# A change to a kernel

A Trainium2 kernel in raw Bass. Each change is traced through the code before it is run; then its result is given, and at the end why.

## The inputs

From the reference program:

~~~python
D_MODEL = 1024
BATCH = 1
SEQ = 512
DEPTH = 2
N_MIXERS = 2
HEAD_DIM_A = 64
DIL_GROUPS = ((128, 1), (512, 4), (2048, 16))
HEADS_PER_GROUP_A = 6
N_HEADS_A = HEADS_PER_GROUP_A * len(DIL_GROUPS)
WIDTH_A = N_HEADS_A * HEAD_DIM_A
N_BUCKETS = 32
T5_MAX_DISTANCE = 1024
N_HEADS_B = 16
QK_NOPE_DIM = 64
QK_ROPE_DIM = 32
V_HEAD_DIM = 64
Q_LORA_RANK = 256
KV_LORA_RANK = 128
WIDTH_B = N_HEADS_B * V_HEAD_DIM
IN_B = Q_LORA_RANK + KV_LORA_RANK + QK_ROPE_DIM + WIDTH_B
ROPE_THETA = 10000.0
Q_BLOCK = 128
DEPTH_A = (DEPTH + N_MIXERS - 1) // N_MIXERS
DEPTH_B = DEPTH // N_MIXERS
DEEPNORM_ALPHA = (2.0 * DEPTH) ** 0.25
DEEPNORM_BETA = (8.0 * DEPTH) ** -0.25
LN_EPS = 1e-5
RMS_EPS = 1e-6
NEG_INF = -1e30
N_META = 16
D_RNN = D_MODEL
LRU_HEADS = 16
LRU_HEAD_DIM = D_RNN // LRU_HEADS
CONV_A = 4
LRU_C = 8.0
D_CONV = D_MODEL
CONV_B = 3
N_GROUPS = 4
EXPERTS_PER_GROUP = 8
N_EXPERTS = N_GROUPS * EXPERTS_PER_GROUP
TOP_K = 2
D_EXPERT = D_MODEL // 2
BLK = 128
def setup_inputs(seed=0):
    out = dict(first_inputs(seed))
    for name, value in second_inputs(seed + 1).items():
        if name != "x":
            out[name + "_2"] = value
    return out
def setup_inputs(seed=0):
    import zlib
    import numpy as np
    out = dict(_drawn_inputs(seed))
    spreads = {}
    factors = {'c': 2.848,
     'rel_bias': 8.0,
     'ada_b': 8.0,
     'a_w_in': 4.845,
     'a_w_out': 6.33,
     'b_w_in': 2.958,
     'b_q_norm': 8.0,
     'b_w_uq': 8.0,
     'b_kv_norm': 8.0,
     'b_w_out': 2.967,
     'lru_conv_b_2': 3.353,
     'lru_b_a_2': 41.419,
     'lru_b_i_2': 21.352,
     'moe_b_group_2': 5.532,
     'moe_b_expert_2': 17.858}
    for name, (base, spread) in spreads.items():
        noise = np.random.default_rng([zlib.crc32(name.encode()), seed]).standard_normal(out[name].shape)
        drawn = base * np.exp(spread * noise) if base else spread * noise
        out[name] = __import__('jax').numpy.asarray(drawn.astype(out[name].dtype))
    for name, factor in factors.items():
        out[name] = (out[name] * factor).astype(out[name].dtype)
    return out
~~~

## The kernel

This version passes the check below. Parts that the changes do not touch are left out, as marked.

~~~python
from collections import deque
from contextlib import ExitStack
import numpy as np
import concourse.bass as bass
from concourse import mybir
F32 = mybir.dt.float32
BF16 = mybir.dt.bfloat16
I32 = mybir.dt.int32
U32 = mybir.dt.uint32
ALU = mybir.AluOpType
ACT = mybir.ActivationFunctionType
AX = mybir.AxisListType
P = 128
D = 1024
DC = D // P
S = 512
NT = S // P
META = 16
TM = META + S
# ... lines 20 to 33 left out
SCALE_B = float(QW) ** -0.5
NE = 32
# ... lines 36 to 39 left out
CAP = 64
HEAVY = 7
FIXED = 2
NBS = NE + HEAVY
NPR = (NBS + 1) // 2
# ... lines 45 to 50 stand in the diff
RING = 6
# ... lines 52 to 65 left out
        step = dil // 4 if g == 2 else 1
# ... lines 67 to 106 left out
STREAM = plan_slabs()
TURN = {k: n for n, k in enumerate(STREAM)}
# ... lines 109 to 125 left out
SLOT, USE, PREV = place_slabs()
# ... lines 127 to 143 left out
BLOCKS = expert_blocks()
assert [c for _, c in BLOCKS] == [NBS - FIXED + i for i in range(FIXED)] + [c for g in range(HEAVY) for c in (
# ... lines 146 to 151 stand in the diff
    if hold:
        after[1:4] = [], [order[0]], [order[1], order[2]]
    return after
def with_router(out, l, order, hold=False):
# ... lines 156 to 210 left out
def build(nc, a, out):
    with ExitStack() as ctx:
        def sb(name, shape, dt=F32):
            return ctx.enter_context(nc.sbuf_tensor(name, shape, dt))
        def sem(name):
            return ctx.enter_context(nc.semaphore(name))
        ring = sb("ring", [P, RING * SLAB])
        arena = sb("arena", [P, 25600])
        lnp = sb("lnp", [P, 2, D])
        gate_b = arena[:, 5120:6144]
        ident = sb("ident", [P, P])
        ones = sb("ones", [P, P])
        before = sb("before", [P, P], BF16)
# ... lines 224 to 230 left out
        spec = sb("spec", [P, 64])
        eps_col = spec[:, 63:64]
# ... lines 233 to 247 left out
        gates = arena[:, 25584:25594].rearrange("p (k t) -> p k t", k=2)
        ps = ctx.enter_context(nc.psum_tensor("ps", [P, 8, 512], F32))
        def at(o, n):
            return arena[:, o:o + n]
        X = at(0, 5 * D).rearrange("p (t d) -> p t d", d=D)
        HT = at(6144, DC * TM).rearrange("p (c t) -> p c t", t=TM)
        R0 = 10368
        M0 = R0 + 1920
# ... lines 256 to 261 left out
        x_first = at(qkv_at[1], NT * D).rearrange("p (t d) -> p t d", d=D)
# ... lines 263 to 309 left out
        xe = [at(M0 + D * i, D) for i in range(2)]
        xeT = [at(M0 + 2048 + 1024 * i, 1024).rearrange("p (c t) -> p c t", t=P) for i in range(2)]
        zg = [at(M0 + 4096 + 256 * i, 256) for i in range(2)]
# ... lines 313 to 319 stand in the diff
        RT = M0 + 4224
# ... lines 321 to 336 left out
        place_i = at(25184 + 3 * NE, 20).bitcast(I32)
# ... lines 338 to 345 left out
        column_no = at(R0 + 14976, P)
# ... lines 347 to 354 left out
        relb = at(R0 + 3328, 18)
# ... lines 356 to 362 stand in the diff
        bvec = dram("bias_vectors", [HPG, 3, 512])
        x1_d = dram("x1_rows", [S, D])
        h_d = [dram(f"h_rows{l}", [(TM, S)[l], D]) for l in range(2)]
        ya_d = [dram(f"assignment_rows{l}", [2 * (TM, S)[l], D]) for l in range(2)]
# ... lines 367 to 372 left out
        consts_in, numbers_set, hot_ready = sem("consts_in"), sem("numbers_set"), sem("hot_ready")
# ... lines 374 to 380 stand in the diff
        csilu_ready, mod_row, mod_sum = sem("csilu_ready"), sem("mod_row"), sem("mod_sum")
        diag_ready = sem("diag_ready")
        turned = sem("turned")
        turn_copied = [sem(f"turn_copied{h}") for h in range(2)]
# ... lines 385 to 389 left out
        var_ready, sd_ready, normed, ln_done = (sem(n) for n in ("var_ready", "sd_ready", "normed", "ln_done"))
# ... lines 391 to 404 left out
        xt_done, xet_copied, xet_half = sem("xt_done"), sem("xet_copied"), sem("xet_half")
        gu_ready, tanh_ready, hs_ready, tg_ready, hb_ready, y_ready, yo_ready = (
# ... lines 407 to 416 stand in the diff
        out_sent = sem("out_sent")
# ... lines 418 to 421 left out
        def slab(turn):
            s = SLOT[turn]
            return ring[:, s * SLAB:(s + 1) * SLAB] if s < RING else at((R0 + 8576, 8192, 4096)[s - RING], SLAB)
# ... lines 425 to 428 left out
        def rows_of(tile):
            return META if tile == 4 else P
# ... lines 431 to 434 left out
        for k in LN_TILES:
            if k[0] not in (2, 4) and k != (3, 4):
# ... lines 437 to 442 stand in the diff
        def first_bank(t, h):
            return ps[:, 4 + 2 * (t % 2) + (h if t < 2 else 0), :]
        def ht_wait(eng, k):
            for h in range(2):
                eng.wait_ge(turn_copied[h], TURNED[(k, 3)] + 1)
# ... lines 448 to 457 left out
        def pair_rows(j):
            return P if 2 * j + 1 < NBS else CAP
# ... lines 460 to 466 stand in the diff
            dims = [list(x) for x in ap.ap]
# ... lines 468 to 485 left out
        def consumed(turn):
            kind, l, s = STREAM[turn]
            if kind == "expert":
                at_, w = s
                return (gate_done, gu_ready, y_ready)[w], NBS * l + BLOCKS_TO[at_]
            if kind == "sc_in":
                return seven_done, LRU_DONE + SEVEN * (SC_PAIR[("conv", 3 + 4 * s[1]) if s[0] else ("gate", 2 + 4 * s[1])] + 1)
            if kind == "lru_in":
                return lru_done, SEVEN * (3 + 4 * (s % 2) - WHOLE_LRU + 1)
            last = {
                "ada": lambda: f"mod{l}_{s}",
                "win_a": lambda: f"qkv{s[1]}_{(2, 5, 9)[s[0]]}" if s[0] < 3 else f"sgA_{3 * s[1] + 2}",
                "wout_a": lambda: "outA_3",
                "win_b": lambda: ("lat_3", "sgB_3", "sgB_7")[s],
                "ukv": lambda: "kn_14", "uq": lambda: "qn_14",
                "wout_b": lambda: "outB_3",
                "lru_out": lambda: "outC_3",
                "sc_out": lambda: "outD_3",
            }[kind]()
            return proj_done, JOB[last] + 1
# ... lines 506 to 542 left out
        def landed(eng, turn):
            eng.wait_ge(slab_landed[SLOT[turn]], 16 * USE[turn])
        def tail_at(t):
            return (0, 8, 16, 44)[t]
# ... lines 547 to 554 stand in the diff
            columns = [c % 4, c % 4 + (kind == "gate")]
# ... lines 556 to 566 left out
        def lru_bank(j, i):
            return ps[:, 4 + (SEVEN * j + i) % 4, 0:LH]
        def token_parts():
# ... lines 570 to 577 stand in the diff
                if PREV[turn] is not None:
                    sp.wait_ge(*consumed(PREV[turn]))
                src = source(*STREAM[turn])
                sp.dma_start(shaped(turn, src.shape[1], src.shape[2]), src).then_inc(slab_landed[SLOT[turn]], 16)
            def experts(l):
                chosen, first = {}, TURN[("expert", l, (0, 0))]
                for _, _, (at_, w) in expert_stream(l):
# ... lines 585 to 597 left out
                    if turn == first + RING + 2:
                        sp.wait_ge(h_out, 16 * (5 if l == 0 else 9))
# ... lines 600 to 612 stand in the diff
# ... lines 613 to 617 left out
                        with sp.Else():
                            sp.nop()
                with sp.Else():
# ... lines 621 to 641 stand in the diff
                for h in range(2):
                    sp.wait_ge(row_done[t], h + 1)
                    sp.dma_start(out[0, P * t:P * (t + 1), 512 * h:512 * h + 512], X[:, t, 512 * h:512 * h + 512]).then_inc(out_sent, 16)
            sp.wait_ge(out_sent, 128)
        @block.tensor
        def _(pe):
# ... lines 648 to 661 left out
            def turn_tile(k, t):
                n = TURNED[(k, t)]
# ... lines 664 to 671 stand in the diff
                    for c in range(4):
                        f = P * (4 * h + c)
                        ins = pe.transpose(b[:, r * c:r * c + r], X[0:r, t, f:f + P], ident[0:r, 0:r])
# ... lines 675 to 681 stand in the diff
                    f = P * (4 * h + c)
                    ins = pe.transpose(first_bank(t, h)[:, P * c:P * (c + 1)], x_first[:, t, f:f + P], ident[:])
# ... lines 684 to 989 left out
            def scores_b(u):
                h, t = unit_b(u)
                U = NUA + u
# ... lines 993 to 1004 left out
            def pv_b(u, ks):
                h, t = unit_b(u)
                U = NUA + u
# ... lines 1008 to 1162 left out
            def block_in(l, n):
                B = NBS * l + n
                tg, tu = (TURN[("expert", l, (BLOCKS[n][0], w))] for w in range(2))
                J = NPR * l + n // 2
                rows_t = xeT[J % 2][:, :, CAP * (n % 2):CAP * (n % 2 + 1)]
                pe.wait_ge(xet_copied, J + 1)
                if n == 0:
                    pe.wait_ge(xet_half, l + 1)
                if B >= 2:
                    pe.wait_ge(hs_ready, B - 1)
                landed(pe, tg)
                wide(expert_slab(tg, 0), 0, rows_t, 2 + B % 2).then_inc(gate_done, 1)
                landed(pe, tu)
                wide(expert_slab(tu, 1), 1, rows_t, 2 + B % 2).then_inc(gu_ready, 1)
            def block_turn(l, n):
                B = NBS * l + n
                if B >= 2:
                    pe.wait_ge(hb_ready, B - 1)
                pe.wait_ge(hs_ready, B + 1)
                turn_hidden(hs[B % 2], 4 + B % 2).then_inc(tg_ready, 1)
            def block_out(l, n):
                B = NBS * l + n
                td = TURN[("expert", l, (BLOCKS[n][0], 2))]
                landed(pe, td)
                if B >= 2:
                    pe.wait_ge(yo_ready, B - 1)
                pe.wait_ge(hb_ready, B + 1)
                down(expert_slab(td, 2), hb[B % 2], 6 + B % 2).then_inc(y_ready, 1)
            def over_blocks(l):
                o, base = ov[l], TURN[("expert", l, (0, 0))] + RING - 1
# ... lines 1193 to 1198 stand in the diff
                            turn_rows(xe[0], CAP).then_inc(o["xt"], 1)
# ... lines 1200 to 1202 left out
                            wide(expert_slab(base + 1, 1), 1, xeT[0][:, :, 0:CAP], 2).then_inc(o["g"], 1)
# ... lines 1204 to 1207 left out
                            pe.wait_ge(o["yo"], j + 1)
# ... lines 1209 to 1220 stand in the diff
                    if n:
                        block_out(l, n - 1)
# ... lines 1223 to 1239 stand in the diff
            turn_tile(4, 3)
            start_early(first, 4, 2, HALVES[1][0], SPLIT)
# ... lines 1242 to 1279 left out
            out_and_turn(5, range(NT), lambda t, middle: token_major(f"outD_{t}", t, lambda k: zT[:, k, P * t:P * (t + 1)], parts_d, middle),
# ... lines 1281 to 1298 stand in the diff
        O_LAST = {}
        for u, (g, h, n) in enumerate(UNITS_A):
# ... lines 1301 to 1317 left out
        def _(act):
            own = [0]
            def mark(ins):
                own[0] += 1
                ins.then_inc(act_own, 1)
            def settle():
                act.wait_ge(act_own, own[0])
# ... lines 1325 to 1340 left out
            def turn_copy(k, t):
                n = TURNED[(k, t)]
                r = rows_of(t)
                for h in range(2 if turned_whole(k, t) else 1):
                    act.wait_ge(turned, 2 * n + 1 + h)
                    src = turn_bank(n, h)
                    for c in range(4):
                        scale, bias = turn_scales(k, t, 4 * h + c)
# ... lines 1349 to 1361 left out
            def combined_and_turned(k, l, order):
                for i, t in enumerate(order):
                    deviation(l, t)
                    if i:
# ... lines 1366 to 1373 stand in the diff
                settle()
                mark(act.activation(squared, x, ACT.Square, bias=tail(t, 1), accum_out=tail(t, 2)))
                settle()
                act.activation(tail(t, 3), tail(t, 2), ACT.Sqrt, bias=eps_col, scale=1.0 / D).then_inc(sd_ready, 1)
            def bank_root(t):
                act.wait_ge(bank_stats, (1, 2, 0, 3)[t])
# ... lines 1380 to 1386 stand in the diff
                r, o = rows_of(t), 32 * (n % 2)
                act.activation(spec[0:r, o + 15:o + 16], spec[0:r, o + 14:o + 15], ACT.Sqrt).then_inc(sd_ready, 1)
                if l == 3:
                    m = COMBINED[(l, t)]
                    act.wait_ge(scale_ready, m + 1)
                    act.activation(X[0:r, t, :], X[0:r, t, :], ACT.Identity, scale=spec[0:r, o + 16:o + 17],
                                   bias=spec[0:r, o + 17:o + 18]).then_inc(normed, 2)
            def first_turn_copy(t, h):
                act.wait_ge(turned, FIRST_TURNS.index((t, h)) + 1)
                for c in range(4):
                    k = 4 * h + c
                    ins = act.activation(HT[:, k, tokens(t)], first_bank(t, h)[:, P * c:P * (c + 1)], ACT.Identity,
                                         bias=mod[:, 0, k:k + 1], scale=mod[:, 0, 8 + k:9 + k])
# ... lines 1400 to 1505 left out
            for u in range(NUB + 2):
                if u < NUB:
                    U = NUA + u
# ... lines 1509 to 1572 left out
            def xet_copy(l, j):
# ... lines 1574 to 1578 left out
                for c in range(last):
                    ins = act.activation(xeT[J % 2][:, c, 0:n], turned_pair(n)[:, c, :], ACT.Identity, scale=row_cols[:, l, 0, c:c + 1],
                                         bias=row_cols[:, l, 1, c:c + 1])
                    if c < last - 1:
                        mark(ins)
                ins.then_inc(xet_copied, 1)
            def gate_tanh(B):
                act.wait_ge(gu_ready, B + 1)
                if B >= 2:
                    act.wait_ge(hs_ready, B - 1)
# ... lines 1589 to 1596 stand in the diff
                for B in range(NBS * l, NBS * (l + 1)):
# ... lines 1598 to 1600 left out
                    if B > NBS * l:
                        yo_copy(B - 1)
# ... lines 1603 to 1613 stand in the diff
                            for c in range(DC):
                                act.activation(xeT[0][:, c, 0:CAP], turned_pair(CAP)[:, c, :], ACT.Identity,
                                               scale=row_cols[:, l, 0, c:c + 1], bias=row_cols[:, l, 1, c:c + 1]).then_inc(o["xc"], 1)
# ... lines 1617 to 1631 stand in the diff
# ... lines 1632 to 1638 left out
            for j in range(len(SC_PAIRS)):
# ... lines 1640 to 1642 left out
                act.activation(part_sum[j % 2], seven_bank(j, 0), ACT.Copy).then_inc(first_kept, 1)
# ... lines 1644 to 1652 stand in the diff
            rescaled(1)
# ... lines 1654 to 1658 left out
        def _(vec):
            own = [0]
            def mark(ins):
                own[0] += 1
                ins.then_inc(vec_own, 1)
            def settle():
                vec.wait_ge(vec_own, own[0])
            def step(ins):
                mark(ins)
                settle()
# ... lines 1669 to 1762 left out
            def logits(l):
# ... lines 1764 to 1768 left out
# ... lines 1769 to 1774 stand in the diff
# ... lines 1775 to 2225 left out
            def hidden(B):
                vec.wait_ge(tanh_ready, B + 1)
                z, b = zg[B % 2], 2 + B % 2
                vec.scalar_tensor_tensor(z, z, 1.0, ps[:, b, 0:256], ALU.add, ALU.mult).then_inc(zg_ready, 1)
                if B >= 2:
                    vec.wait_ge(tg_ready, B - 1)
                vec.wait_ge(zg_ready, B + 1)
                vec.scalar_tensor_tensor(hs[B % 2], z, 0.5, ps[:, b, 256:512], ALU.mult, ALU.mult).then_inc(hs_ready, 1)
            def hidden_copy(B):
                if B >= 2:
                    vec.wait_ge(y_ready, B - 1)
                vec.wait_ge(tg_ready, B + 1)
                vec.tensor_copy(hb[B % 2], turned_hidden(4 + B % 2)).then_inc(hb_ready, 1)
# ... lines 2239 to 2245 stand in the diff
                        alpha(l, n - 1)
# ... lines 2247 to 2256 stand in the diff
                            vec.scalar_tensor_tensor(zg[0], zg[0], 1.0, ps[:, 2, 0:256], ALU.add, ALU.mult).then_inc(o["z"], 1)
                            vec.wait_ge(o["z"], j + 1)
                            vec.scalar_tensor_tensor(hs[0], zg[0], 0.5, ps[:, 2, 256:512], ALU.mult, ALU.mult).then_inc(o["hs"], 1)
                            vec.wait_ge(o["tg"], j + 1)
                            vec.tensor_copy(hb[0], turned_hidden(4)).then_inc(o["h"], 1)
# ... lines 2262 to 2268 stand in the diff
                vec.wait_ge(lnp_in, 32 * (3 + 2 * l))
                step(vec.scalar_tensor_tensor(x, x, ALPHA, lnp[0:r, 0, :], ALU.mult, ALU.mult))
                vec.scalar_tensor_tensor(x, lnp[0:r, 1, :], ALPHA, x, ALU.mult, ALU.add).then_inc(alpha_done, 1)
            def first_rows(l):
                vec.wait_ge(xt_done, NPR * l + 1)
                for c in range(DC // 2, DC):
                    ins = vec.tensor_scalar(xeT[NPR * l % 2][:, c, :], turned_pair(P)[:, c, :], row_cols[:, l, 0, c:c + 1],
                                            row_cols[:, l, 1, c:c + 1], ALU.mult, ALU.add)
# ... lines 2277 to 2311 stand in the diff
                settle()
                vec.bn_aggr(spec[:, tail_at(t) + 1:tail_at(t) + 3], parts).then_inc(bank_stats, 1)
            def tail_scale(t):
                vec.wait_ge(sd_ready, LN[(5, 0)] + t + 1)
                step(vec.reciprocal(tail(t, 4), tail(t, 3)))
                if t == 2:
                    vec.tensor_tensor(tail(t, 5), tail(t, 1), tail(t, 4), ALU.mult).then_inc(scale_ready, 1)
                else:
                    vec.scalar_tensor_tensor(tail(t, 5), tail(t, 1), -1.0, tail(t, 4), ALU.mult, ALU.mult).then_inc(scale_ready, 1)
# ... lines 2321 to 2361 left out
            def convolved(c):
# ... lines 2363 to 2365 left out
                for k in (1, 2):
# ... lines 2367 to 2378 stand in the diff
            done(vec, "cv_0")
# ... lines 2380 to 2395 left out
            clear_routing()
# ... lines 2397 to 2409 stand in the diff
            tail_scale(3)
            tail_affine(1, first=1)
# ... lines 2412 to 2414 left out
        def _(pool):
            own = [0]
            def mark(ins):
                own[0] += 1
                ins.then_inc(pool_own, 1)
            def settle():
                pool.wait_ge(pool_own, own[0])
# ... lines 2422 to 2545 left out
            def scatter_rows(l, column, of):
                return pool.indirect_dma_start(out=ya_half[l],
                                               out_offset=bass.IndirectOffsetOnAxis(ap=half_id[:, column:column + 1], axis=0),
                                               in_=of, in_offset=None, bounds_check=4 * (TM if l == 0 else S) - 1, oob_is_err=False)
# ... lines 2550 to 2554 left out
            def scatter(l, n):
                B = NBS * l + n
                pool.wait_ge(yo_ready, B + 1)
                scatter_rows(l, n, yo[B % 2]).then_inc(yo_sent[B % 2], 16)
            def experts(l):
                pool.wait_ge(h_out, 16 * (5 if l == 0 else 9))
                pool.wait_ge(tok_ready, 4 * l + 2)
# ... lines 2562 to 2571 stand in the diff
                        pool.wait_ge(*consumed(max(t for t in range(len(STREAM)) if SLOT[t] == LENT and STREAM[t][1] == 0)))
                        pool.dma_start(X[0:META, 4, :], h_d[0][S:TM, :]).then_inc(meta_back, 16)
                    if l == 1 and n == NBS - 2:
                        pool.wait_ge(alpha_done, 9)
                        load_lnp(5)
                for par in range(2):
                    pool.wait_ge(yo_sent[par], SENT(l, par))
                o = ov[l]
# ... lines 2580 to 2590 stand in the diff
                with pool.Else():
# ... lines 2592 to 2600 stand in the diff
                    for t in range(NT):
# ... lines 2602 to 2644 left out
~~~

## The check

Each version is built for the chip and then run in the instruction-level simulator with its race detector on. The run must end, and the outputs must be finite and agree with the reference within bounds. A version can fail by a data race, a semaphore race, a deadlock, NaN or inf, wrong values, a read of memory that it has not written, or a refusal by the build. The simulator fills memory that was never written with NaN and refuses most reads of bytes that still belong to an earlier tile.

## Change 1, to the kernel above

~~~diff
--- before.py
+++ after.py
@@ -45,6 +45,8 @@
 NOVER = 16
 NBLK = NBS + NOVER
 EMPTY = 1 << 12
+LATE = 2
+EARLY = NBS - LATE
 ALPHA = 4.0 ** 0.25
 LN_EPS = 1e-5
 RMS_EPS = 1e-6
@@ -146,6 +148,7 @@
     2 * g, 2 * g + 1, *range(2 * HEAVY + 3 * g, 2 * HEAVY + 3 * g + 3))] + list(range(5 * HEAVY, NBS - FIXED))
 LENT_BACK = sum(s <= LAST_LENT for s, _ in BLOCKS)
 BLOCKS_TO = [sum(s <= t for s, _ in BLOCKS) for t in range(NE)]
+LATE_ID = [c for _, c in BLOCKS[EARLY:]]
 assert len(BLOCKS) == NBS and sorted(c for _, c in BLOCKS) == list(range(NBS))
 def routers_after(order, hold):
     after = [[order[i - 1]] if i else [] for i in range(len(order))]
@@ -313,7 +316,13 @@
         hs = [at(M0 + 4608 + 256 * i, 256) for i in range(2)]
         hb = [at(M0 + 5120 + 256 * i, 256).rearrange("p (c h t) -> p h c t", c=2, h=2) for i in range(2)]
         yo = [at(M0 + 5632 + 512 * i, 512) for i in range(2)]
-        yin = [at(R0 + 2 * D * i, 2 * D).rearrange("p (k d) -> p k d", k=2) for i in range(5)]
+        late_place = at(24960, 20)
+        late_one = at(24980, 10)
+        late_pick = at(24990, 10)
+        late_col = [at(25000 + 10 * i, 10) for i in range(LATE)]
+        late_hot = [[at(M0 + 512 * i + P * t, P) for t in range(NT)] + [at((R0 + 13320, 25024)[i], P)] for i in range(LATE)]
+        late_rows = [[at(M0 + D + 512 * i + P * t, P) for t in range(NT)] + [at(25152 + META * i, META)] for i in range(LATE)]
+        yo_over = at(M0 + 3072, 512)
         rw = at(R0 + 12672, 2 * DC * 36).rearrange("p (l c n) -> p l c n", l=2, c=DC)
         rb = at(R0 + 13248, 72).rearrange("p (l n) -> p l n", l=2)
         lg = at(R0 + 13320, 5 * 40).rearrange("p (t n) -> p t n", n=40)
@@ -356,7 +365,6 @@
         hsel = lnp[0:HPG, 0, 0:GC * P].rearrange("p (c f) -> p c f", f=P)
         meta_x = X[:, 4, :]
         squared = at(6144, D)
-        gate_diag = at(R0 + 8576, 4 * P).rearrange("p (t k f) -> p t k f", t=2, k=2)
         mod_rows = [at(512 * i, 512) for i in range(4)]
         def dram(name, shape, dt=F32):
             return nc.dram_tensor(name, shape, dt, kind="Internal").ap()
@@ -374,7 +382,7 @@
         rot_in = sem("rot_in")
         meta_back = sem("meta_back")
         fold_meta_set = sem("fold_meta_set")
-        x_in = [sem(f"x_in{t}") for t in range(NT)]
+        tile_in = [sem(f"tile_in{t}") for t in range(5)]
         meta_in, x_back, x1_out, x1_back = (sem(n) for n in ("meta_in", "x_back", "x1_out", "x1_back"))
         pool_own, pool_set = sem("pool_own"), sem("pool_set")
         vec_own, act_own = sem("vec_own"), sem("act_own")
@@ -407,10 +415,11 @@
             sem(n) for n in ("gu_ready", "tanh_ready", "hs_ready", "tg_ready", "hb_ready", "y_ready", "yo_ready"))
         zg_ready, gate_done = sem("zg_ready"), sem("gate_done")
         yo_sent = [sem(f"yo_sent{i}") for i in range(2)]
-        yin_in = [sem(f"yin_in{t}") for t in range(5)]
         alpha_done, scale_ready = sem("alpha_done"), sem("scale_ready")
-        comb_done = sem("comb_done")
-        gate_diags, summed_tile, bank_stats, row_scaled = (sem(n) for n in ("gate_diags", "summed_tile", "bank_stats", "row_scaled"))
+        partial_ready, late_hot_ready, late_turned, late_ready, late_summed, late_added = (
+            sem(n) for n in ("partial_ready", "late_hot_ready", "late_turned", "late_ready", "late_summed", "late_added"))
+        zero_sent = sem("zero_sent")
+        bank_stats, row_scaled = (sem(n) for n in ("bank_stats", "row_scaled"))
         row_done = [sem(f"row_done{t}") for t in range(NT)]
         ov = [{n: sem(f"over_{n}{l}") for n in ("w", "x", "xt", "xc", "g", "t", "z", "hs", "tg", "h", "y", "yo", "out")}
               for l in range(2)]
@@ -437,6 +446,7 @@
                 LN_DONE[k] = len(LN_DONE) + 1
         COMBINED = {k: i for i, k in enumerate(k for k in LN_TILES if k[0] in (3, 5))}
         TURNED = {k: i for i, k in enumerate((k, t) for k in range(6) for t in (ORDER_C if k == 3 else ((4,) if 2 <= k <= 4 else ()) + (0, 1, 2, 3)))}
+        LATE_TURNS = TURNED[(4, 4)]
         def taken(eng, name):
             eng.wait_ge(proj_free[JOB[name] % 2], JOB[name] // 2 + 1)
         FIRST_TURNS = [(t, h) for pair in ((0, 1), (2, 3)) for h in range(2) for t in pair]
@@ -460,7 +470,7 @@
         def turned_pair(n):
             return ps[:, 0:2, :].rearrange("p b (c t) -> p (b c) t", t=P)[:, :, 0:n]
         def turn_bank(n, h):
-            return ps[:, 4 + 2 * (n % 2) + h, :]
+            return ps[:, (4 if LATE_TURNS <= n < LATE_TURNS + 5 else 4 + 2 * (n % 2)) + h, :]
         def done(eng, name):
             eng.wait_ge(proj_done, JOB[name] + 1)
         def backwards(ap):
@@ -547,8 +557,6 @@
         def tail(t, i):
             c = tail_at(t) + i
             return spec[:, c:c + 1]
-        def tail_rows(t):
-            return ps[:, 2 * (t - 1):2 * t, :].rearrange("p b f -> p (b f)") if t in (1, 2) else X[:, t, :]
         def weight_parts(j):
             kind, c = SC_PAIRS[j]
             turns = [TURN[("sc_in", 0, (t, c // 4))] for t in ((1, 2) if kind == "conv" else (0, 0))]
@@ -570,8 +578,27 @@
             return [HT[:, 4 * h:4 * h + 4, META - 2 + SH * n:META - 2 + SH * (n + 1)] for h in range(2) for n in range(2)]
         def seven_bank(j, i):
             return ps[:, (SEVEN * j + i + 4) % 8, 0:SH]
+        def sent_before(B):
+            return 16 * sum(b % NBS < EARLY for b in range(B % 2, B, 2))
         def SENT(l, par):
-            return 16 * ((NBS * (l + 1) + 1 - par) // 2)
+            return sent_before(NBS * (l + 1) + (par + l + 1) % 2)
+        YIN_SLOTS = [{}, {}]
+        for t in range(len(STREAM)):
+            if STREAM[t][0] == "expert":
+                YIN_SLOTS[STREAM[t][1]][SLOT[t]] = t
+        YIN_TURNS = [(YIN_SLOTS[0][0], YIN_SLOTS[0][1]), (YIN_SLOTS[1][7], YIN_SLOTS[1][6])]
+        def yin(l, t):
+            if t == 4:
+                return lnp[:]
+            return slab(YIN_TURNS[l][t // 2])[:, 2 * D * (t % 2):2 * D * (t % 2 + 1)].rearrange("p (k d) -> p k d", k=2)
+        def yin_landed(l, t):
+            return 16 if t == 4 else 16 * (l + 2)
+        def tile_sum(l, t):
+            b = (0, 2, 6, 6, 0)[t] if l == 0 else 2 * t
+            return ps[0:rows_of(t), b:b + 2, :].rearrange("p b f -> p (b f)")
+        def late_half(l, t, h):
+            b = ((0, 2, 6, 6, 0)[t] if l == 0 else 2 * t) + h
+            return ps[0:rows_of(t), b, :]
         @block.sync
         def _(sp):
             def dense(turn):
@@ -600,13 +627,12 @@
                         sp.wait_ge(xe_landed[NPR * l % 2], 16 * (NPR * l // 2 + 1))
                     sp.dma_start(expert_slab(turn, w), expert_source(l, chosen[at_], w)).then_inc(slab_landed[SLOT[turn]], 16)
                 if l == 0:
-                    for turn in range(first + 3 * NE, first + 3 * NE + 2):
-                        dense(turn)
+                    dense(first + 3 * NE)
                 o, base = ov[l], first + RING - 1
-                sp.wait_ge(y_ready, NBS * (l + 1))
                 sp.wait_ge(route_ready, l + 1)
                 n_over = sp.value_load(over_i[0:1, NOVER:NOVER + 1], min_val=0, max_val=NOVER)
                 with sp.If(n_over > 0):
+                    sp.wait_ge(y_ready, NBS * (l + 1))
                     for j in range(NOVER):
                         with sp.If(n_over > j):
                             if j:
@@ -621,21 +647,27 @@
                     sp.nop()
                 for par in range(2):
                     sp.wait_ge(yo_sent[par], SENT(l, par))
+                sp.wait_ge(zero_sent, 32 * (l + 1))
+                if l == 0:
+                    sp.wait_ge(alpha_done, 5)
+                for turn in YIN_TURNS[l]:
+                    sp.wait_ge(*consumed(turn))
                 for t in ((4, 0, 1, 2, 3), range(NT))[l]:
                     r = rows_of(t)
-                    sp.dma_start(yin[t][0:r], ya_d[l][2 * P * t:2 * P * t + 2 * r, :].rearrange("(p k) d -> p k d", k=2))\
-                      .then_inc(yin_in[t], 16)
+                    sp.dma_start(yin(l, t)[0:r], ya_d[l][2 * P * t:2 * P * t + 2 * r, :].rearrange("(p k) d -> p k d", k=2))\
+                      .then_inc(tile_in[t], 16)
             e0, e1 = TURN[("expert", 0, (0, 0))], TURN[("expert", 1, (0, 0))]
             for turn in range(4):
                 dense(turn)
             for t in range(NT):
-                sp.dma_start(x_first[:, t, :], a["x"][0, P * t:P * (t + 1), :]).then_inc(x_in[t], 16)
+                sp.dma_start(x_first[:, t, :], a["x"][0, P * t:P * (t + 1), :]).then_inc(tile_in[t], 16)
             for turn in range(4, e0):
                 dense(turn)
             experts(0)
-            for t in range(5):
-                sp.wait_ge(yin_in[t], 16)
-            for turn in range(e0 + 3 * NE + 2, e1):
+            for turn in range(e0 + 3 * NE + 1, e1):
+                for i, lent in enumerate(YIN_TURNS[0]):
+                    if PREV[turn] == lent:
+                        sp.wait_ge(partial_ready, 3 + 2 * i)
                 dense(turn)
             experts(1)
             for t in (0, 1, 2, 3):
@@ -664,8 +696,9 @@
                 r = rows_of(t)
                 for h in range(2):
                     if n >= 2:
-                        pe.wait_ge(turn_copied[0], n - 1)
-                        pe.wait_ge(turn_copied[1], n - 1)
+                        one = LATE_TURNS <= n <= LATE_TURNS + 5
+                        pe.wait_ge(turn_copied[0], n if one else n - 1)
+                        pe.wait_ge(turn_copied[1], n if one else n - 1)
                     if (k - 1, t) in LN:
                         pe.wait_ge(normed, 2 * LN[(k - 1, t)] + 1 + h)
                     b = turn_bank(n, h)
@@ -675,7 +708,7 @@
                     ins.then_inc(turned, 1)
             def first_turn(t, h):
                 if h == 0:
-                    pe.wait_ge(x_in[t], 16)
+                    pe.wait_ge(tile_in[t], 16)
                 if t >= 2:
                     pe.wait_ge((first_act, first_vec)[t % 2], h + 1)
                 for c in range(4):
@@ -1193,6 +1226,9 @@
                 pe.wait_ge(route_ready, l + 1)
                 n_over = pe.value_load(over_i[0:1, NOVER:NOVER + 1], min_val=0, max_val=NOVER)
                 with pe.If(n_over > 0):
+                    last_block(l)
+                    pe.wait_ge(yo_ready, NBS * (l + 1))
+                    pe.wait_ge(late_ready, LATE * (l + 1))
                     for j in range(NOVER):
                         with pe.If(n_over > j):
                             pe.wait_ge(o["x"], 16 * (j + 1))
@@ -1209,12 +1245,41 @@
                         with pe.Else():
                             pe.nop()
                 with pe.Else():
-                    pe.nop()
+                    last_block(l)
+            def turn_late(l, i):
+                pe.wait_ge(late_hot_ready, LATE * l + i + 1)
+                if i == 0:
+                    pe.wait_ge(xet_copied, NPR * (l + 1))
+                else:
+                    pe.wait_ge(late_ready, LATE * l + i)
+                for t in range(5 if l == 0 else 4):
+                    r = rows_of(t)
+                    ins = pe.transpose(ps[:, t // 4, P * (t % 4):P * (t % 4) + r], late_hot[i][t][0:r, :], ident[0:r, 0:r])
+                ins.then_inc(late_turned, 1)
+            def last_block(l):
+                block_in(l, NBS - 1)
+                turn_late(l, 1)
+                block_out(l, NBS - 2)
+                block_turn(l, NBS - 1)
+                block_out(l, NBS - 1)
+            def late_sums(l, order):
+                pe.wait_ge(late_ready, LATE * (l + 1))
+                for t in order:
+                    r = rows_of(t)
+                    if l == 0 and t in (1, 3):
+                        pe.wait_ge(late_added, {1: 1, 3: 4}[t])
+                    for i in range(LATE):
+                        B = NBS * l + EARLY + i
+                        pe.wait_ge(yo_ready, B + 1)
+                        for h in range(2):
+                            s = slice(CAP * h, CAP * (h + 1))
+                            ins = pe.matmul(late_half(l, t, h), late_rows[i][t][s, 0:r], yo[B % 2][s, :], start=i == 0, stop=i == LATE - 1)
+                    ins.then_inc(late_summed, 1)
             def experts(l):
                 pe.wait_ge(proj_free[0], (count[0] + 1) // 2)
                 pe.wait_ge(proj_free[1], count[0] // 2)
                 turn_pair(l, 0)
-                for n in range(NBS):
+                for n in range(NBS - 1):
                     block_in(l, n)
                     if n == 0:
                         turn_pair(l, 1)
@@ -1223,17 +1288,19 @@
                     block_turn(l, n)
                     if n % 2 and n + 3 < NBS:
                         turn_pair(l, (n + 3) // 2)
-                block_out(l, NBS - 1)
-                pe.wait_ge(yo_ready, NBS * (l + 1))
+                turn_late(l, 0)
                 over_blocks(l)
             route(0)
             experts(0)
             HALVES = ((META - 2, META - 2 + 257), (META - 2 + 257, TM))
             first = [(f"{n}_0", t, shaped(t, DC, 512), slice(0, P), HALVES)
                      for n, t in (("cg", TURN[("sc_in", 0, (1, 0))]), ("cv", TURN[("sc_in", 0, (2, 0))]))]
+            late_sums(0, (4, 0, 2))
             turn_tile(4, 4)
+            late_sums(0, (1,))
             turn_tile(4, 0)
             turn_tile(4, 1)
+            late_sums(0, (3,))
             start_early(first, 4, 0, 0, META + P)
             turn_tile(4, 2)
             start_early(first, 4, 1, META + P, HALVES[1][0])
@@ -1281,18 +1348,7 @@
                          router(1))
             route(1)
             experts(1)
-            pe.wait_ge(alpha_done, 9)
-            for t in (1, 2):
-                for h in range(2):
-                    pe.matmul(ps[:, 2 * (t - 1) + h, :], ident[:], X[:, t, 512 * h:512 * h + 512], start=True, stop=False)
-            pe.wait_ge(gate_diags, 4)
-            for t in (1, 2):
-                pe.wait_ge(yin_in[t], 32)
-                for h in range(2):
-                    for k in range(2):
-                        ins = pe.matmul(ps[:, 2 * (t - 1) + h, :], gate_diag[:, t - 1, k, :], yin[t][:, k, 512 * h:512 * h + 512],
-                                        start=False, stop=k == 1)
-                ins.then_inc(summed_tile, 1)
+            late_sums(1, range(NT))
             assert count[0] == len(JOBS)
         GELU_C = float(np.sqrt(2.0 / np.pi))
         ztmp = at(R0 + 13056, D)
@@ -1366,8 +1422,8 @@
                         turn_copy(k, order[i - 1])
                 turn_copy(k, order[-1])
             def sums(t):
-                x = tail_rows(t)
-                act.wait_ge(summed_tile, t)
+                x = X[:, t, :]
+                act.wait_ge(late_added, 5 + t + 1)
                 mark(act.activation(squared, x, ACT.Copy, accum_out=tail(t, 0)))
                 settle()
                 mark(act.activation(tail(t, 1), tail(t, 0), ACT.Copy, scale=-1.0 / D))
@@ -1380,7 +1436,7 @@
                 act.activation(tail(t, 3), tail(t, 2), ACT.Sqrt, bias=eps_col).then_inc(sd_ready, 1)
             def rescaled(t):
                 act.wait_ge(scale_ready, 5 + t + 1)
-                act.activation(X[:, t, :], tail_rows(t), ACT.Identity, scale=tail(t, 4), bias=tail(t, 5)).then_inc(normed, 2)
+                act.activation(X[:, t, :], X[:, t, :], ACT.Identity, scale=tail(t, 4), bias=tail(t, 5)).then_inc(normed, 2)
             def deviation(l, t):
                 n = LN[(l, t)]
                 act.wait_ge(var_ready, n + 1)
@@ -1589,8 +1645,10 @@
                 act.activation(zg[B % 2], ps[:, 2 + B % 2, 0:256], ACT.Tanh, scale=0.5).then_inc(tanh_ready, 1)
             def yo_copy(B):
                 act.wait_ge(y_ready, B + 1)
-                if B >= 2:
-                    act.wait_ge(yo_sent[B % 2], 16 * (B // 2))
+                if sent_before(B):
+                    act.wait_ge(yo_sent[B % 2], sent_before(B))
+                if B in (1, NBS):
+                    act.wait_ge(zero_sent, 32 * (B // NBS + 1))
                 act.activation(yo[B % 2], ps[:, 6 + B % 2, :], ACT.Copy).then_inc(yo_ready, 1)
             def experts(l):
                 xet_copy(l, 0)
@@ -1603,11 +1661,12 @@
                     n = B - NBS * l
                     if n % 2 and n + 3 < NBS:
                         xet_copy(l, (n + 3) // 2)
-                yo_copy(NBS * (l + 1) - 1)
+                mark(act.activation(spec[:, 62:63], eps_col, ACT.Sqrt))
                 o = ov[l]
                 act.wait_ge(route_ready, l + 1)
                 n_over = act.value_load(over_i[0:1, NOVER:NOVER + 1], min_val=0, max_val=NOVER)
                 with act.If(n_over > 0):
+                    yo_copy(NBS * (l + 1) - 1)
                     for j in range(NOVER):
                         with act.If(n_over > j):
                             act.wait_ge(o["xt"], j + 1)
@@ -1617,15 +1676,13 @@
                             act.wait_ge(o["g"], j + 1)
                             act.activation(zg[0], ps[:, 2, 0:256], ACT.Tanh, scale=0.5).then_inc(o["t"], 1)
                             act.wait_ge(o["y"], j + 1)
-                            if j == 0:
-                                act.wait_ge(yo_sent[0], SENT(l, 0))
-                            else:
+                            if j:
                                 act.wait_ge(o["out"], 16 * j)
-                            act.activation(yo[0], ps[:, 6, :], ACT.Copy).then_inc(o["yo"], 1)
+                            act.activation(yo_over, ps[:, 6, :], ACT.Copy).then_inc(o["yo"], 1)
                         with act.Else():
                             act.nop()
                 with act.Else():
-                    act.nop()
+                    yo_copy(NBS * (l + 1) - 1)
             def route(l):
                 act.wait_ge(pg_in, l + 1)
                 nt = 5 if l == 0 else 4
@@ -1644,9 +1701,6 @@
             normed_and_turned(5, 4, range(NT))
             route(1)
             experts(1)
-            act.wait_ge(gate_diags, 4)
-            mark(act.activation(tail(2, 3), eps_col, ACT.Sqrt))
-            settle()
             bank_root(0)
             rescaled(0)
             bank_root(1)
@@ -1769,6 +1823,7 @@
                 return tile
             def clear_routing():
                 vec.wait_ge(rw_in, 16 * 8)
+                mark(vec.memset(eps_col, LN_EPS))
                 mark(vec.memset(lg, 0.0))
                 mark(vec.memset(ohb, 0.0))
                 mark(vec.memset(cnt[:, 3, :], 0.0))
@@ -2239,7 +2294,7 @@
             def experts(l):
                 vec.wait_ge(row_cols_in, 64)
                 first_rows(l)
-                for n in range(NBS):
+                for n in range(NBS - 1):
                     hidden(NBS * l + n)
                     hidden_copy(NBS * l + n)
                     if 1 <= n < 5:
@@ -2247,10 +2302,18 @@
                     if l == 0 and n == LENT_BACK + 3:
                         vec.wait_ge(meta_back, 16)
                         alpha(0, 4)
+                    if n == EARLY - 1:
+                        late_hots(l)
+                late_copy(l, 0)
+                def last_block():
+                    hidden(NBS * (l + 1) - 1)
+                    late_copy(l, 1)
+                    hidden_copy(NBS * (l + 1) - 1)
                 o = ov[l]
                 n_over = vec.value_load(over_i[0:1, NOVER:NOVER + 1], min_val=0, max_val=NOVER)
-                vec.wait_ge(y_ready, NBS * (l + 1))
                 with vec.If(n_over > 0):
+                    last_block()
+                    vec.wait_ge(y_ready, NBS * (l + 1))
                     for j in range(NOVER):
                         with vec.If(n_over > j):
                             vec.wait_ge(o["t"], j + 1)
@@ -2262,7 +2325,7 @@
                         with vec.Else():
                             vec.nop()
                 with vec.Else():
-                    vec.nop()
+                    last_block()
             def alpha(l, t):
                 r, x = rows_of(t), X[0:rows_of(t), t, :]
                 vec.wait_ge(h_out, 16 * (5 if l == 0 else 9))
@@ -2277,35 +2340,58 @@
                     if c < DC - 1:
                         mark(ins)
                 ins.then_inc(xet_half, 1)
-            def combine(l, t, between=None):
-                n = COMBINED[(3 + 2 * l, t)]
+            def late_hots(l):
+                tiles = range(5 if l == 0 else 4)
+                vec.wait_ge(xt_done, NPR * l + EARLY // 2 + 1)
+                settle()
+                step(vec.tensor_copy(late_place, place_i))
+                step(vec.tensor_scalar(late_one, late_place[:, 0:10], 1.0, None, ALU.add))
+                pick, one, blocks = (x.rearrange("p (t k) -> p t k", k=2) for x in (late_pick, late_one, late_place[:, 10:20]))
+                for i in range(LATE):
+                    step(vec.scalar_tensor_tensor(pick, blocks, float(LATE_ID[i]), one, ALU.is_equal, ALU.mult))
+                    step(vec.tensor_reduce(late_col[i][:, 0:5], pick, AX.X, ALU.add))
+                    step(vec.tensor_scalar(late_col[i][:, 0:5], late_col[i][:, 0:5], 1.0, None, ALU.subtract))
+                    step(vec.scalar_tensor_tensor(pick, blocks, float(LATE_ID[i]), gates.rearrange("p k t -> p t k"), ALU.is_equal, ALU.mult))
+                    step(vec.tensor_reduce(late_col[i][:, 5:10], pick, AX.X, ALU.add))
+                    for t in tiles:
+                        r = rows_of(t)
+                        ins = vec.tensor_scalar(late_hot[i][t][0:r], column_no[0:r], late_col[i][0:r, t:t + 1], late_col[i][0:r, 5 + t:6 + t],
+                                                ALU.is_equal, ALU.mult)
+                        if t == tiles[-1]:
+                            ins.then_inc(late_hot_ready, 1)
+                        else:
+                            mark(ins)
+            def late_copy(l, i):
+                vec.wait_ge(late_turned, LATE * l + i + 1)
+                if l == 0:
+                    mark(vec.tensor_copy(late_rows[i][4], ps[:, 1, 0:META]))
+                vec.tensor_copy(at(M0 + D + 512 * i, 512), ps[:, 0, :]).then_inc(late_ready, 1)
+            def partial(l, t, between=None):
                 r = rows_of(t)
-                x, y = X[0:r, t, :], yin[t][0:r]
+                x, y = X[0:r, t, :], yin(l, t)[0:r]
                 vec.wait_ge(alpha_done, 5 if l == 0 else 9)
-                vec.wait_ge(yin_in[t], 16 * (l + 1))
+                vec.wait_ge(tile_in[t], yin_landed(l, t))
                 mark(vec.scalar_tensor_tensor(x, y[:, 0, :], gates[0:r, 0, t:t + 1], x, ALU.mult, ALU.add))
                 if between:
                     between()
                 settle()
-                ins = vec.scalar_tensor_tensor(x, y[:, 1, :], gates[0:r, 1, t:t + 1], x, ALU.mult, ALU.add)
+                vec.scalar_tensor_tensor(x, y[:, 1, :], gates[0:r, 1, t:t + 1], x, ALU.mult, ALU.add).then_inc(partial_ready, 1)
+            def add_late(l, t, between=None):
+                n = COMBINED[(3 + 2 * l, t)]
+                vec.wait_ge(late_summed, n + 1 if l else (4, 0, 2, 1, 3).index(t) + 1)
+                vec.wait_ge(partial_ready, n + 1)
+                x = X[0:rows_of(t), t, :]
+                vec.tensor_tensor(x, x, tile_sum(l, t), ALU.add).then_inc(late_added, 1)
+                if between:
+                    between()
+                vec.wait_ge(late_added, n + 1)
                 if l == 0:
-                    ins.then_inc(comb_done, 1)
-                    vec.wait_ge(comb_done, n + 1)
                     statistics(3, t)
-                else:
-                    step(ins)
             def scaled(t):
                 _, mean, inv, shift = inverse_deviation(3, t)
                 vec.scalar_tensor_tensor(shift, mean, -1.0, inv, ALU.mult, ALU.mult).then_inc(scale_ready, 1)
-            def gates_spread():
-                step(vec.memset(eps_col, LN_EPS))
-                for t in (1, 2):
-                    for k in range(2):
-                        vec.tensor_scalar(gate_diag[:, t - 1, k, :], ident[:], gates[:, k, t:t + 1], None, ALU.mult).then_inc(gate_diags, 1)
             def tile_statistics(t):
-                if t == 1:
-                    vec.wait_ge(summed_tile, 1)
-                x = tail_rows(t)
+                x = X[:, t, :]
                 parts = spec[:, 32:44]
                 for h in range(2):
                     mark(vec.bn_stats(parts[:, 6 * h:6 * h + 6], x[:, 512 * h:512 * h + 512]))
@@ -2367,12 +2453,18 @@
                     step(vec.scalar_tensor_tensor(y, z[:, k:S + k], tap(k), y, ALU.mult, ALU.add))
             route(0)
             experts(0)
-            vec.wait_ge(y_ready, NBS)
+            partial(0, 4)
+            partial(0, 0)
+            partial(0, 1)
+            add_late(0, 4)
+            add_late(0, 0, lambda: scaled(4))
+            partial(0, 2, lambda: scaled(0))
+            add_late(0, 1)
+            partial(0, 3, lambda: scaled(1))
+            add_late(0, 2)
+            add_late(0, 3, lambda: scaled(2))
+            scaled(3)
             weights_sum(0)
-            order = (4, 0, 1, 2, 3)
-            for i, t in enumerate(order):
-                combine(0, t, (lambda: scaled(order[i - 1])) if i else None)
-            scaled(3)
             turn_copy(4, 3)
             tokens_sum()
             taken(vec, "cg_0")
@@ -2397,13 +2489,16 @@
             finish_and_turn(5, range(NT), lambda t, h: residual(4, t, f"outD_{t}", h), logits(1), choose(1, range(NT)))
             route(1)
             experts(1)
-            gates_spread()
-            combine(1, 0)
+            partial(1, 0)
+            partial(1, 1)
+            add_late(1, 0)
             tile_statistics(0)
-            tail_scale(0)
+            partial(1, 2, lambda: tail_scale(0))
+            add_late(1, 1)
             tile_statistics(1)
-            tail_scale(1)
-            combine(1, 3)
+            add_late(1, 2)
+            partial(1, 3, lambda: tail_scale(1))
+            add_late(1, 3)
             tile_statistics(3)
             vec.wait_ge(lnp_in, 32 * 6)
             tail_scale(2)
@@ -2562,10 +2657,15 @@
                 for j in range(2):
                     gather(l, j)
                 pool.wait_ge(tok_ready, 4 * l + 4)
+                mark(pool.memset(yo[1], 0.0))
+                settle()
+                for n in range(EARLY, NBS):
+                    scatter_rows(l, n, yo[1]).then_inc(zero_sent, 16)
                 gather(l, 2)
                 gather(l, 3)
                 for n in range(NBS):
-                    scatter(l, n)
+                    if n < EARLY:
+                        scatter(l, n)
                     if n % 2 and (n + 7) // 2 < NPR:
                         gather(l, (n + 7) // 2)
                     if l == 0 and n == LENT_BACK:
@@ -2580,11 +2680,12 @@
                 pool.wait_ge(route_ready, l + 1)
                 n_over = pool.value_load(over_i[0:1, NOVER:NOVER + 1], min_val=0, max_val=NOVER)
                 with pool.If(n_over > 0):
+                    pool.wait_ge(late_turned, LATE * (l + 1))
                     for j in range(NOVER):
                         with pool.If(n_over > j):
                             gather_rows(l, slot_tok[0:CAP, NBS + j:NBS + j + 1], xe[0][0:CAP]).then_inc(o["x"], 16)
                             pool.wait_ge(o["yo"], j + 1)
-                            scatter_rows(l, NBS + j, yo[0]).then_inc(o["out"], 16)
+                            scatter_rows(l, NBS + j, yo_over).then_inc(o["out"], 16)
                             pool.wait_ge(o["out"], 16 * (j + 1))
                         with pool.Else():
                             pool.nop()
@@ -2592,9 +2693,9 @@
                     pool.nop()
             def combined(l, order):
                 for t in order:
-                    pool.wait_ge(yin_in[t], 16 * (l + 1))
+                    pool.wait_ge(tile_in[t], yin_landed(l, t))
                 if l == 0:
-                    pool.wait_ge(alpha_done, 5)
+                    pool.wait_ge(partial_ready, 1)
                     load_lnp(3)
                 pool.wait_ge(lnp_in, 32 * (4 + 2 * l))
                 if l == 0:
~~~

### Trace

1. The diff, hunk by hunk.
- Constants LATE=2 and EARLY=37, plus LATE_ID.
- Arena views late_place, late_one, late_pick, late_col, late_hot, late_rows and yo_over replace yin; gate_diag goes.
- x_in and yin_in become tile_in[5].
- comb_done, gate_diags and summed_tile go; partial_ready, late_hot_ready, late_turned, late_ready, late_summed, late_added and zero_sent come.
- LATE_TURNS is added, and turn_bank uses banks 4-5 for five turns. tail_rows goes.
- sent_before, YIN_TURNS, yin, yin_landed, tile_sum and late_half are added, and SENT is changed.
- Sync: one early dense load, moved waits, yin into slabs, and partial_ready waits.
- Tensor: turn_late, last_block and late_sums.
- Scalar: new waits in yo_copy, yo_over, the last copy inside both branches, and a warming Sqrt into spec column 62.
- Vector: eps_col set in clear_routing, late_hots, late_copy, partial and add_late.
- Pool: zeroes yo[1], scatters zeros for blocks 37 and 38, skips their scatter, and reloads lnp after partial_ready 1.

2. Scatter counts. `sent_before(B)` counts same-parity b with b % 39 < 37. SENT(0,0)=sent_before(40): evens 0..36, 19 of them, 304. SENT(0,1)=sent_before(39): odds 1..35, 18, 288. SENT(1,0)=sent_before(78): 39 evens without 38 and 76, 37, 592. SENT(1,1)=sent_before(79): 39 odds without 37 and 77, 592. The pool issues exactly those, so the counts agree.

3. Does the zero scatter race with yo[1]? The memset is settled before two DMAs of 16 each. The first writers of yo[1], B=1 and B=39, wait for `zero_sent` 32 and 64. Sync waits for 32*(l+1) before reading the assignment rows. Closed on these lines. Whether half_id for columns 37 and 38 is ready at tok_ready 4l+4 depends on left-out lines.

4. tile_in counts. Tiles 0..3 take 16 from x, 32 at layer 0 and 48 at layer 1; yin_landed gives 16*(l+2). Tile 4 gets only 16, and yin_landed gives 16. These match.

5. Can yin overwrite live bytes? Tile 4 goes to lnp after `sp.wait_ge(alpha_done, 5)`, and the reload waits partial_ready 1, the completion of partial(0,4). Slabs are taken after consumed(turn). The next layer-0 loads into them wait 3 (tiles 4,0,1) and 5 (all), matching the partial order 4,0,1,2,3. Where turn e0+96 is placed is in left-out lines.

6. Late one-hots. For tiles 0..3 late_hot lies at M0..M0+1024, which is xe[0]. The vector engine waits xt_done 20l+19, so pair 18 has been turned out of xe[0]; pair 19 uses xe[1]. For tiles 0..3 late_rows lies in xe[1] and is written after turn_late(0), which waits xet_copied 20(l+1). An overflow gather into xe[0] waits late_turned 2(l+1). yo_over lies in xeT[1], last read by block_in(38), before o["y"]. These overlaps are ordered. The contents of column_no are not printed.

7. Does the split last block hang? Tensor runs block_in(38), turn_late(1), block_out(37), block_turn(38), block_out(38). Vector has done late_copy(0) on late_turned 1, then hidden(38), late_copy(1) and hidden_copy(38). turn_late(1) needs late_ready 1, already given. late_copy(1) needs late_turned 2, given by turn_late(1) without help from vector's later work. block_turn(38) needs hs_ready 39, from hidden(38). yo_copy(38) needs yo_sent[0] 304, which scatter(36) supplies. Every wait has an earlier producer in either branch.

8. Row tiles in late_sums. For h=0 the operands start at partition 0, for h=1 at 64, and each h has its own bank; both blocks of one h use the same row tile. The Trainium skill's PSUM page says that different row tiles must not write one bank together; within a tile's sum they do not. The start flag is on i == 0 only, once per bank per sum.

9. Which banks do the layer-0 sums use? `b = (0, 2, 6, 6, 0)[t]` gives t=0 bank 0, t=1 bank 2, t=2 bank 6, t=3 bank 6 and t=4 bank 0, each with its neighbour. late_half uses the same tuple. So tile 4 and tile 0 share banks 0-1, and tiles 2 and 3 share 6-7.

10. Waits guarding reuse: `if l == 0 and t in (1, 3): pe.wait_ge(late_added, {1: 1, 3: 4}[t])`. Vector adds in order 4,0,1,2,3. Tile 3 waits for 4, meaning tile 2 has been added, so banks 6-7 are safe. Tile 1 waits for 1, meaning tile 4 has been added, but tile 1 uses banks 2-3, which tile 4 never touched.

11. The sharer of tile 4's banks is tile 0. The call is `late_sums(0, (4, 0, 2))`. Trip t=4: four matmuls to partitions 0-15 of banks 0 and 1, late_summed 1. Trip t=0: the guard is skipped because 0 is not in (1, 3). The wait on yo_ready 38 is already met, as is yo_ready 39 by the time tile 4 has finished issuing. A matmul with start=True then writes partitions 0-127 of bank 0, then bank 1.

12. Could vector have read tile 4 first? `add_late(0, 4)` waits `late_summed` >= 1 and `partial_ready` >= 1, then reads `ps[0:16, 0:2, :]`. Nothing on tensor between late_summed 1 and tile 0's first matmul waits for late_added. Vector also performs partial(0,4), partial(0,0) and partial(0,1) first, all needing DMA arrivals, while tensor needs only late_ready 2 and the yo copies. No semaphore orders the read against tile 0's write. By data the meta tile is likely to receive tile 0's contribution; by ordering, a read and a write of quadrant 0 of banks 0-1 are unordered. The suspicion stands.

13. Remaining places. turn_bank gives banks 4-5 to (4,4)..(4,3), away from 0-3 and 6-7, and `one` raises the wait to n. Layer 1 uses b = 2t, all eight banks, with distinct tiles 0..3; banks 6-7 held blocks 76 and 77, whose copies precede the tile 3 matmuls through yo_ready. The eps_col set now precedes the tail; the printed clear_routing call covers layer 1, and the layer-0 call is not printed.

14. Weighing. Steps 2 to 8 close on their waits, apart from the unprinted parts noted. Steps 9 to 12 show tile 0 writing the PSUM banks that tile 4's pending vector read uses, with no ordering path on any schedule, since the guard sits on tile 1 instead. Wrong values in the meta rows would follow, but the race detector should report the unordered access first. Forecast: a data race in PSUM banks 0-1 at layer 0's late sums.

Verdict before the run: it fails with a data race (chance of passing: 4 in 100).

### Result

The version deadlocked.

~~~text
DeadlockException: Deadlock detected!
simulate(): machine quiescent with 15 timeline(s) still parked — deadlock:
  Core 0: DVE waits for an instruction of its own.
  The program has branches, so an instruction said to be still to come may never run.
  Core 0: DVE is stuck at I-18204 (TensorScalarPtr, kernel.py:2378): vec_own (Sem134) is 592 and must be >= 593. DVE I-18207 (TensorScalarPtr, kernel.py:2374) would add 1, but comes 2 instructions after this wait, on the same engine; 272 more instructions would add to it.
  Core 0: PL is stuck at I-20422 (DMACopy, kernel.py:2553): partial_ready (Sem210) is 0 and must be >= 1. DVE I-18204 (TensorScalarPtr, kernel.py:2378) would add 1, but DVE is stuck at it; 8 more instructions would add to it.
  Core 0: PE is stuck at I-8620 (Matmult, kernel.py:707): normed (Sem158) is 26 and must be >= 27. ACT I-14578 (Activation, kernel.p
~~~

## Trying a fix

DVE waits in `settle()` before the second instruction of `partial` for `vec_own` 593, but has 592. `last_block()` is traced in both arms of `vec.If(n_over > 0)`. At layer 0, its `late_copy(l, 1)` marks the copy into `late_rows[i][4]`, so `own[0]` rises twice while one arm adds once. Pool's wait for `partial_ready` follows; PE's `normed` wait likely does too (the message is cut there). A repair can start both arms from one count; resetting `own[0]` keeps the increment. Steps 9 to 12 hold a second fault, not yet reached: tiles 4 and 0 share banks 0-1, while tile 1 has the guard. Swapping the banks of tiles 0 and 1, in both tuples, puts the guard on the sharer.

~~~diff
--- before.py
+++ after.py
@@ -595,8 +595,8 @@
             return 16 if t == 4 else 16 * (l + 2)
         def tile_sum(l, t):
-            b = (0, 2, 6, 6, 0)[t] if l == 0 else 2 * t
+            b = (2, 0, 6, 6, 0)[t] if l == 0 else 2 * t
             return ps[0:rows_of(t), b:b + 2, :].rearrange("p b f -> p (b f)")
         def late_half(l, t, h):
-            b = ((0, 2, 6, 6, 0)[t] if l == 0 else 2 * t) + h
+            b = ((2, 0, 6, 6, 0)[t] if l == 0 else 2 * t) + h
             return ps[0:rows_of(t), b, :]
         @block.sync
@@ -2312,4 +2312,5 @@
                 o = ov[l]
                 n_over = vec.value_load(over_i[0:1, NOVER:NOVER + 1], min_val=0, max_val=NOVER)
+                marked = own[0]
                 with vec.If(n_over > 0):
                     last_block()
@@ -2326,4 +2327,5 @@
                             vec.nop()
                 with vec.Else():
+                    own[0] = marked
                     last_block()
             def alpha(l, t):
~~~

Either arm now adds one to `vec_own` and leaves one in `own[0]`, so the stuck wait asks for 592. Tile 0 moves to banks 2-3, free after `hs_ready` 39, and tile 1 reuses banks 0-1 after `late_added` 1, already on the PE side. Vector adds tile 4 before it needs tile 1's sum, so no cycle appears. Everything after `partial(0, 4)` is still untried, including the slab reuse and the tail, and may hold another fault. Chance of passing: 77 in 100.

The patched version passed the check.

The run passes, so the `vec_own` count now agrees with the arm taken and no further fault shows. It ran both mends together, so neither was tested alone; nothing was run on a chip. The patch cures the faults: it adds no wait and gives up no part of the change. Swapping the two banks serves `late_added` 1 where it already stood. The printed branch lines of the other engines hold no `mark`; the helpers `wide`, `down` and `turn_hidden`, which the tensor branches call, are left out. Which arm of `n_over > 0` the run took is not printed.

## Why change 1 failed

The deciding rule comes from the code: a wait whose count is kept in Python must not ask for more than the path that runs will add before it, or it never ends. A count that is too low lets `settle()` pass before the marked work is done. Before the change, the printed arms of `vec.If` held no `mark`; the overflow work signals through the semaphores in `ov`, so tracing both arms left `own[0]` true. A chip would hang too (not run), since the Trainium skill's page on debugging hangs names unsatisfiable semaphore waits as a cause.

The second fault has its own rule: a matmul that overwrites a result in a PSUM bank and quadrant which another engine has yet to read must be ordered after that read.

The trace in hindsight. Step 7 went wrong. It concluded "Every wait has an earlier producer in either branch" after following only the named semaphores. The private count in `own[0]` was assumed to survive two tracings of `last_block()`. The printed `mark`, the `if l == 0:` in `late_copy`, the two calls and the `settle()` in `partial` showed the excess before the run.

Steps 9 to 12 found a real second fault. The first run could not show it: the vector engine stopped at the first `partial`, before `add_late(0, 4)` reads the banks.

Step 14 ranked that race first, although the count stops the vector engine earlier, and it wrongly took step 7 as closed. The counts in step 2 hold.

To carry over. When a change puts a helper in one or both arms of a runtime branch, count the helper's increments of any build-time semaphore counter once per tracing and once per run, and compare them at the next wait.
